# A change to a kernel

A Trainium2 kernel in raw Bass. Each change is traced through the code before it is run; then its result is given, and at the end why.

## The inputs

From the reference program:

~~~python
D_MODEL = 1024
BATCH = 1
SEQ = 512
DEPTH = 1
HEAD_DIM = 64
GROUP_WIDTH = D_MODEL // 4
MIX_WIDTH = 4 * GROUP_WIDTH
N_GROUP_HEADS = GROUP_WIDTH // HEAD_DIM
SHORT_CONV_K = 3
DSWA_CONFIGS = ((128, 1), (512, 4), (2048, 16))
POOL_WINDOWS = (2, 4, 8, 16)
POOL_GROUP = GROUP_WIDTH // len(POOL_WINDOWS)
ROPE_THETA = 500000.0
ROPE_DIM = HEAD_DIM // 4
Q_BLOCK = 128
MEM_LEN = 256
XA_HEADS = 4
XA_HEAD_DIM = D_MODEL // XA_HEADS
D_FF = ((8 * D_MODEL // 3 + 127) // 128) * 128
FFN_CONV_K = 3
RMS_EPS = 1e-6
NEG_INF = -1e30
FORGET_BIAS_INIT = 3.0
N_IN = 3 * GROUP_WIDTH + 3 * GROUP_WIDTH + 3 * GROUP_WIDTH + N_GROUP_HEADS + GROUP_WIDTH
N_MIXERS = 2
N_HYENA_LAYERS = (DEPTH + N_MIXERS - 1) // N_MIXERS
N_NA_LAYERS = DEPTH // N_MIXERS
GRID_W = 64
HY_SHORT_CONV = 3
HY_EMB_DIM = 33
HY_N_BANDS = (HY_EMB_DIM - 1) // 2
HY_FILTER_WIDTH = 64
HY_FAST_DECAY_PCT = 0.3
HY_SLOW_DECAY_PCT = 1.5
HY_DECAY_TARGET = 1e-2
NA_HEADS = 16
NA_KH = 8
NA_KW = 16
def setup_inputs(seed=0):
    out = dict(first_inputs(seed))
    for name, value in second_inputs(seed + 1).items():
        if name != "x":
            out[name + "_2"] = value
    return out
def setup_inputs(seed=0):
    import zlib
    import numpy as np
    out = dict(_drawn_inputs(seed))
    spreads = {}
    factors = {'b_forget': 64.0,
     'pool_scale': 5.553,
     'g_xa': 8.0,
     'g_mem': 8.0,
     'g_ffn': 3.406,
     'norm_mix_2': 3.19,
     'norm_ffn_2': 13.656,
     'norm_final_2': 23.158,
     'hy_b_in_2': 3.112,
     'hy_conv_b_2': 3.36,
     'hy_f_b1_2': 8.0,
     'hy_f_b2_2': 8.0,
     'hy_f_b3_2': 8.0,
     'hy_f_freq_2': 8.0,
     'hy_b_out_2': 27.577}
    for name, (base, spread) in spreads.items():
        noise = np.random.default_rng([zlib.crc32(name.encode()), seed]).standard_normal(out[name].shape)
        drawn = base * np.exp(spread * noise) if base else spread * noise
        out[name] = __import__('jax').numpy.asarray(drawn.astype(out[name].dtype))
    for name, factor in factors.items():
        out[name] = (out[name] * factor).astype(out[name].dtype)
    return out
~~~

## The kernel

This version passes the check below. Parts that the changes do not touch are left out, as marked.

~~~python
from contextlib import ExitStack
import concourse.bass as bass
import numpy as np
from concourse import mybir
F32 = mybir.dt.float32
F32R = mybir.dt.float32r
I32 = mybir.dt.int32
ACT = mybir.ActivationFunctionType
ALU = mybir.AluOpType
AX = mybir.AxisListType
P = 128
D = 1024
T = 512
M = 256
KT = D // P
NT = T // P
HD = 64
FF = 2816
FT = FF // P
FFN_GROUPS = (8, 8, 6)
# ... lines 21 to 28 left out
PI_IN = 3.1415925
HALF_PI = float(np.float32(np.pi / 2))
# ... lines 31 to 37 stand in the diff
n_pairs = 0
for name, pairs in SECTIONS:
    FIRST[name] = n_pairs
    n_pairs += pairs
PAIRS = n_pairs
VEC = {}
# ... lines 44 to 48 left out
    VEC[name] = n_cols
    n_cols += cols
VECS = n_cols
MLP_JOB = (2, 8, 12)
def program(nc, a):
    with ExitStack() as ctx:
        base = 16512
        def at(name, shape, dt, offset):
            return nc.alloc_sbuf_tensor_at(name, shape, dt, offset=base + offset)
        def sem(name):
            return ctx.enter_context(nc.semaphore(name))
        KB = 1024
        h = at("h", [P, KT, T], F32, 0)
        op_hi = [at("opA_hi", [P, KT, T], F32R, 16 * KB), at("opB_hi", [P, KT, T], F32R, 48 * KB)]
        op_lo = [at("opA_lo", [P, KT, T], F32R, 32 * KB), at("opB_lo", [P, KT, T], F32R, 64 * KB)]
# ... lines 64 to 67 left out
        vecs = at("vecs", [P, VECS], F32, o); o += 4 * ((VECS + 7) // 8 * 8)
        ident = at("ident", [P, P], F32, o); o += 512
        ones = at("ones", [P, P], F32, o); o += 512
        rstd = at("rstd", [P, T], F32, o); o += 2048
# ... lines 72 to 83 left out
        filter_norm = at("filter_norm", [P, 8], F32, o); o += 32
        gvec_first = at("gvec_first", [P, KT], F32, o); o += 32
        c1 = (o + 31) // 32 * 32
# ... lines 87 to 123 left out
        bias = at("bias", [P, T], F32, c2 + 8 * KB)
# ... lines 125 to 128 left out
        z_pad = at("z_pad", [P, 2, 2, 520], F32, c1)
        conv = at("conv", [P, 2, 2, T], F32, c1 + 9 * KB)
        s_feat = at("s_feat", [P, KT, T], F32, c1 + 18 * KB)
# ... lines 132 to 137 stand in the diff
        g_dram = nc.dram_tensor("g_dram", [2, 4, P, 2 * T], F32, kind="Internal").ap()
        x_in = [sem(f"x_in{i}") for i in range(4)]
        raw_in = [sem("raw_in0"), sem("raw_in1")]
        vecs_in, small_in, mem_in = sem("vecs_in"), sem("small_in"), sem("mem_in")
        tri_in, pool_in, late_in, mask_in, x_again = (sem(n) for n in (
            "tri_in", "pool_in", "late_in", "mask_in", "x_again"))
        g_out = [sem("g_out0"), sem("g_out1")]
        g_back = [sem("g_back0"), sem("g_back1")]
        hi_ready, lo_ready = sem("hi_ready"), sem("lo_ready")
        chunk_done, bank_read = sem("chunk_done"), sem("bank_read")
        made_ones = sem("made_ones")
        next_hi, next_lo, squared, summed = sem("next_hi"), sem("next_lo"), sem("squared"), sem("summed")
        norm_sum, norm_mean, norm_root, norm_rstd = sem("norm_sum"), sem("norm_mean"), sem("norm_root"), sem("norm_rstd")
# ... lines 151 to 161 left out
        bcast_done, bcast_read = sem("bcast_done"), sem("bcast_read")
        vt_done, vt_read = sem("vt_done"), sem("vt_read")
        gen_done, gen_exp, gen_taps, gen_abs, gen_fold, gen_hi, gen_lo = (sem(n) for n in (
            "gen_done", "gen_exp", "gen_taps", "gen_abs", "gen_fold", "gen_hi", "gen_lo"))
        decay_abs, fnorm_done, fnorm_read, g_staged = (sem(n) for n in ("decay_abs", "fnorm_done", "fnorm_read", "g_staged"))
        tapped, conved, gated, act_prod, act_hi, act_lo = (sem(n) for n in (
            "tapped", "conved", "gated", "act_prod", "act_hi", "act_lo"))
        hz_bias, hz_tap, hz_done = sem("hz_bias"), sem("hz_tap"), sem("hz_done")
        st_done, st_hi, st_lo = sem("st_done"), sem("st_hi"), sem("st_lo")
# ... lines 171 to 181 stand in the diff
            start, tiles = (SCORE_AT[u % 4], u % 4 + 1) if u < 32 else (M * (u % 4), M // P)
            return scores[:, start:start + tiles * P]
        class Steps:
            def __init__(self, eng, counter):
                self.eng, self.counter, self.n, self.origin = eng, counter, 0, None
            def link(self, ins):
                ins.then_inc(self.counter, 1)
                self.n += 1
                self.eng.wait_ge(self.counter, self.n if self.origin is None else self.origin + self.n)
            def start(self, i, per):
                self.origin, self.per, self.before = i * per, per, self.n
            def end(self, count):
                assert self.n - self.before == self.per, (self.n - self.before, self.per)
                self.origin, self.n = None, self.before + count * self.per
# ... lines 196 to 207 left out
        def _(pool):
# ... lines 209 to 250 left out
            pool.wait_ge(gen_exp, 16)
            pool.wait_ge(gen_done, 8)
# ... lines 253 to 258 stand in the diff
            def load_spectrum(n):
                pool.dma_start(g_spec[:, n % 2].rearrange("p a t -> p (a t)"), g_dram[n // 4, n % 4]).then_inc(g_back[n % 2], 16)
            load_spectrum(0)
            load_spectrum(1)
            for n in range(8):
                t = spec[:, n % 2]
                pool.wait_ge(spec_mul, n + 1)
# ... lines 266 to 270 left out
        def _(act):
            A = nc.scalar
            def split_hi(m, p, first=False):
                act.wait_ge(raw_in[p], 16 * m + 16)
                if not first:
                    act.wait_ge(chunk_done, 4 * m + (2 * p - 2))
                A.copy(w_hi[:, p, :], raw[:, p, :]).then_inc(hi_ready, 1)
            def split_after(g):
                if g + 2 < PAIRS:
                    split_hi((g + 2) // 2, g % 2)
# ... lines 281 to 396 left out
                if u == 15:
                    exp_unit(16)
# ... lines 399 to 404 stand in the diff
                        if gname:
                            if tile is None:
                                hi = op_hi[dst][:, bass.ds(d + j, 1), :].rearrange("p a t -> p (a t)")
                                g = (gvec_first[:, bass.ds(d + j, 1)] if gname == "gvec_first" else
                                     vecs[:, bass.ds(d + (VEC[gname] + j), 1)])
                            else:
                                hi = op_hi[dst][:, tile, :]
                                g = vec(gname, tile)
                            A.activation(hi, h[:, bass.ds(d + j, 1), :].rearrange("p a t -> p (a t)"), ACT.Copy,
                                         scale=g).then_inc(next_hi, 1)
                        A.activation(sq[:, j, :], h[:, bass.ds(d + j, 1), :].rearrange("p a t -> p (a t)"),
                                     ACT.Square).then_inc(squared, 1)
                        if gname == "gvec_first":
                            A.activation(sq_next[:, j, :], h[:, bass.ds(d + j, 1), :].rearrange("p a t -> p (a t)"), ACT.Square,
                                         scale=vecs[:, bass.ds(d + (VEC["g_final"] + j), 1)]).then_inc(squared_next, 1)
# ... lines 420 to 432 stand in the diff
                act.wait_ge(masked, 32 + u + 1)
                A.activation(unit_scores(32 + u), ps[:, 4 + u % 2, 0:M], ACT.Exp, scale=-1.0,
                             bias=low[:, u:u + 1], accum_out=total[:, u:u + 1]).then_inc(exped, 1)
# ... lines 436 to 452 left out
            def ffn_up(section, count, base_tiles, gated_only):
                with act.Fori(0, count // 2) as i:
                    for p in range(2):
                        m = FIRST[section] // 2 + i
# ... lines 457 to 475 stand in the diff
                    for p in range(2):
                        split_hi(FIRST[section] // 2 + i + 1, p)
            for g in range(3):
                ffn_up(f"up1_{g}", FFN_GROUPS[g], 8 * g, 0)
                if g < 2:
                    ffn_down(f"down1_{g}")
# ... lines 482 to 529 stand in the diff
                if g < 2:
                    ffn_down(f"down2_{g}")
# ... lines 532 to 538 left out
        def _(dve):
            V = nc.vector
            S = Steps(dve, vstep)
            def split_lo(m, p):
                dve.wait_ge(hi_ready, 2 * m + (p + 1))
                V.tensor_tensor(w_lo[:, p, :], raw[:, p, :], w_hi[:, p, :].bitcast(F32), ALU.subtract).then_inc(lo_ready, 1)
            def split_after(g):
                if g + 2 < PAIRS:
                    split_lo((g + 2) // 2, g % 2)
            def product(c):
                dve.wait_ge(chunk_done, c + 1)
# ... lines 550 to 564 left out
            def lo_part(out, src, hi):
                return V.tensor_tensor(out, src, hi.bitcast(F32), ALU.subtract)
# ... lines 567 to 829 left out
            def tail(first, gname, dst, isq, iop, bias_name=None, unroll=False):
                S.link(V.memset(acc[:], 0.0))
                if gname == "gvec_first":
                    S.link(V.memset(acc_next[:], 0.0))
                def one(m, p, d, n):
# ... lines 835 to 847 stand in the diff
                            dve.wait_ge(next_hi, n + (8 * iop + j + 1))
                            V.scalar_tensor_tensor(op_lo[dst][:, bass.ds(d + j, 1), :].rearrange("p a t -> p (a t)"), hd, g,
                                                   op_hi[dst][:, bass.ds(d + j, 1), :].rearrange("p a t -> p (a t)").bitcast(F32),
                                                   ALU.mult, ALU.subtract).then_inc(next_lo, 1)
                        dve.wait_ge(squared, n + (8 * isq + j + 1))
                        V.tensor_tensor(acc[:], acc[:], sq[:, j, :], ALU.add).then_inc(summed, 1)
                        dve.wait_ge(summed, n + (8 * isq + j + 1))
                        if gname == "gvec_first":
                            dve.wait_ge(squared_next, n + (j + 1))
                            V.tensor_tensor(acc_next[:], acc_next[:], sq_next[:, j, :], ALU.add).then_inc(summed_next, 1)
                            dve.wait_ge(summed_next, n + (j + 1))
# ... lines 859 to 871 stand in the diff
            dve.wait_ge(x_again, 16)
            tail("w_out", "g_xa", 0, 1, 1)
# ... lines 874 to 900 left out
            S.link(V.tensor_tensor(gvec_first[:], vec("g_final", 0, 8), vec("norm_mix_2", 0, 8), ALU.mult))
# ... lines 902 to 929 left out
            def down(section):
# ... lines 931 to 938 left out
                dve.wait_ge(bank_read, 2 * FIRST[section] + 8)
# ... lines 940 to 945 left out
            dve.wait_ge(norm_sum, 4)
# ... lines 947 to 955 stand in the diff
            dve.wait_ge(norm_rstd, 6)
            V.memset(z_pad[:, :, :, 0:1], 0.0)
            S.link(V.memset(z_pad[:, :, :, 1 + T:2 + T], 0.0))
            hy_pairs = FIRST["hy_in"]
            def hy_conv(i, p, finish):
                m = hy_pairs // 2 + i
                for j in range(2):
                    product(4 * m + (2 * p + j))
                    V.tensor_tensor(z_pad[:, p, j, 1:1 + T], ps[:, 2 * p + j, :], rstd[:], ALU.mult).then_inc(bank_read, 1)
                split_lo(m + 1, p)
                for j in range(2):
                    f = 4 * i + (2 * p + j)
                    dve.wait_ge(hz_tap, f + 1)
                    S.link(V.scalar_tensor_tensor(conv[:, p, j, :], z_pad[:, p, j, 0:T],
                                                  vecs[:, bass.ds(f + VEC["hy_conv"], 1)], conv[:, p, j, :], ALU.mult, ALU.add))
                    finish(j, V.scalar_tensor_tensor, z_pad[:, p, j, 2:2 + T], vecs[:, bass.ds(f + (VEC["hy_conv"] + 48), 1)],
                           conv[:, p, j, :])
            with dve.Fori(0, 4) as i:
                S.start(i, 8)
                for p in range(2):
                    def into_s(j, stt, z, w, c):
                        S.link(stt(c, z, w, c, ALU.mult, ALU.add))
                        if j == 1:
                            V.tensor_tensor(s_feat[:, bass.ds(2 * i + p, 1), :].rearrange("p a t -> p (a t)"), conv[:, p, 0, :],
# ... lines 980 to 1051 stand in the diff
                    for p in range(2):
                        m = FIRST[section] // 2 + i
                        n = 2 * i + (base_tiles + p)
                        for j in range(2):
                            product(4 * m + (2 * p + j))
                            V.tensor_tensor(z_pad[:, p, j, 0:T], ps[:, 2 * p + j, :], rstd[:], ALU.mult).then_inc(bank_read, 1)
                        split_lo(m + 1, p)
                        dve.wait_ge(bank_read, 4 * m + (2 * p + 2))
# ... lines 1060 to 1067 stand in the diff
                    down(f"down2_{g}")
            tail("down2_2", None, None, 5, None, unroll=True)
# ... lines 1070 to 1074 left out
        def _(pe):
            W = nc.tensor
            def weight(part, p, j, k):
                return part[:, p, j * CHUNK + k * P:j * CHUNK + (k + 1) * P]
            def passes(out, w, x, start, stop):
                W.matmul(out, w[0], x[0], start=start, stop=False)
                W.matmul(out, w[0], x[1], start=False, stop=False)
                return W.matmul(out, w[1], x[0], start=False, stop=stop)
            def pair_ready(g):
                pe.wait_ge(lo_ready, g + 1)
            def chunk(p, j, x, out, ks=range(KT), n_k=KT, operand=None, count=0):
                for k in ks:
                    if operand is not None:
                        pe.wait_ge(operand, count + k + 1)
# ... lines 1089 to 1108 stand in the diff
                            chunk_norms(c)
                for c in range(wide, 4):
                    p, j = c // 2, c % 2
                    if j == 0:
                        pe.wait_ge(lo_ready, 2 * m + p + 1)
# ... lines 1114 to 1120 stand in the diff
                        for j in range(2):
                            pe.wait_ge(bank_read, 4 * m + (2 * p + j - 3))
                            chunk(p, j, x, ps[:, 2 * p + j, :], range(n_k), n_k).then_inc(chunk_done, 1)
            X = [(op_hi[0], op_lo[0]), (op_hi[1], op_lo[1])]
            def norm_matmul(isq, bank=7):
                pe.wait_ge(summed, 8 * isq + 8)
                W.matmul(ps[:, bank, :], ones[:], acc[:], start=True, stop=True).then_inc(norm_sum, 1)
# ... lines 1128 to 1252 left out
            def keys_broadcast(s):
                pe.wait_ge(gen_taps, s)
# ... lines 1255 to 1273 stand in the diff
            pe.wait_ge(misc_read, 21)
            qk_unit(0)
            qk_unit(1)
            pe.wait_ge(mem_lo, KT)
            for u, (s, i) in enumerate(UNITS):
# ... lines 1279 to 1321 left out
                if i == 3 and n == 3:
# ... lines 1323 to 1325 left out
                        pe.wait_ge(vt_read, 4)
                    for t in range(4):
# ... lines 1328 to 1334 stand in the diff
            pe.wait_ge(pv_lo, 4)
            pe.wait_ge(bank_read, 2 * FIRST["w_out"])
# ... lines 1337 to 1386 left out
                    x_pv(u - 2)
            pe.wait_ge(pv_lo, 20)
# ... lines 1389 to 1409 stand in the diff
                        pair_ready(g)
                    pe.wait_ge(y_lo, 8 * half + 2 * q + 2)
                    for f in range(2):
# ... lines 1413 to 1425 stand in the diff
    pos = np.arange(T)
    n_fft = 2 * T
# ... lines 1428 to 1470 left out
def chunk_of(w, tile, n_k=KT):
# ... lines 1472 to 1474 left out
def kernel(**inputs):
# ... lines 1476 to 1478 left out
    const = constants()
# ... lines 1480 to 1487 stand in the diff
        for j in range(4):
            chunks.append(np.concatenate([const[part][j * P:(j + 1) * P] for part in ("inv_re", "inv_im")], axis=1))
# ... lines 1490 to 1500 left out
    def ffn(left, right, down):
        for g in range(3):
# ... lines 1503 to 1505 left out
            take(down[8 * g * P:(8 * g + FFN_GROUPS[g]) * P], range(8), FFN_GROUPS[g])
# ... lines 1507 to 1515 stand in the diff
    hy_cols = lambda x: by_tile(x)[:, hy_order]
    cols = {name: by_tile(v[name][0]) for name in ("g_mix", "g_xa", "g_mem", "g_ffn", "norm_mix_2", "norm_ffn_2", "pool_scale")}
    cols["g_final"] = by_tile(v["g_final"])
# ... lines 1519 to 1524 left out
    cols["hy_skip"] = by_tile(v["hy_skip_2"][0])
    cols["hy_b_out"] = by_tile(v["hy_b_out_2"][0])
# ... lines 1527 to 1529 left out
    vecs = np.concatenate([cols[name] for name in VEC], axis=1)
    pool_w = np.zeros((P, 2, P), np.float32)
    for i in range(4):
        at = 64 * (i % 2)
# ... lines 1534 to 1556 left out
~~~

## The check

Each version is built for the chip and then run in the instruction-level simulator with its race detector on. The run must end, and the outputs must be finite and agree with the reference within bounds. A version can fail by a data race, a semaphore race, a deadlock, NaN or inf, wrong values, a read of memory that it has not written, or a refusal by the build. The simulator fills memory that was never written with NaN and refuses most reads of bytes that still belong to an earlier tile.

## Change 1, to the kernel above

~~~diff
--- before.py
+++ after.py
@@ -31,7 +31,8 @@
 SECTIONS = [("w_in", 10), ("k_mem", 4), ("dft_g0", 2), ("v_mem", 4), ("dft_g1", 2), ("w_out", 4), ("xq", 4), ("xo", 4)]
 for g in range(3):
     SECTIONS += [(f"up1_{g}", FFN_GROUPS[g]), (f"down1_{g}", 4)]
-SECTIONS += [("hy_in", 12), ("dft_s0", 2), ("idft_0", 2), ("dft_s1", 2), ("idft_1", 2), ("hy_out", 4)]
+SECTIONS += [("hy_in", 12), ("dft_s0", 2), ("dft_s1a", 1), ("idft_0", 2), ("dft_s1b", 1), ("idft_1", 2),
+             ("hy_out", 4)]
 for g in range(3):
     SECTIONS += [(f"up2_{g}", FFN_GROUPS[g]), (f"down2_{g}", 4)]
 FIRST = {}
@@ -132,8 +133,9 @@
         x0_feat = at("x0_feat", [P, KT, T], F32, c1 + 34 * KB)
         g_spec = at("g_spec", [P, 2, 2, T], F32, c1 + 9 * KB)
         spec = at("spec", [P, 2, 4, T], F32, c1 + 50 * KB)
-        sq_next = at("sq_next", [P, 2, T], F32, c1 + 18 * KB)
-        acc_next = at("acc_next", [P, T], F32, c1 + 22 * KB)
+        hy_tmp = at("hy_tmp", [P, 2, 2, T], F32, c1)
+        sq_next = at("sq_next", [P, 2, T], F32, c1 + 50 * KB)
+        acc_next = at("acc_next", [P, T], F32, c1 + 54 * KB)
         ps = ctx.enter_context(nc.psum_tensor("ps", [P, 8, T], F32))
         g_dram = nc.dram_tensor("g_dram", [2, 4, P, 2 * T], F32, kind="Internal").ap()
         x_in = [sem(f"x_in{i}") for i in range(4)]
@@ -171,11 +173,13 @@
         spec_mul, spec_sum, y_hi, y_lo = sem("spec_mul"), sem("spec_sum"), sem("y_hi"), sem("y_lo")
         squared_next, summed_next, gen_acc, acc_zero = sem("squared_next"), sem("summed_next"), sem("gen_acc"), sem("acc_zero")
         skip_s, hy_val, u_hi, u_lo = sem("skip_s"), sem("hy_val"), sem("u_hi"), sem("u_lo")
+        first_rstd, h2_scaled = sem("first_rstd"), sem("h2_scaled")
         h2_made, out_made, stored = sem("h2_made"), sem("out_made"), sem("stored")
         zeroed = sem("zeroed")
         block = ctx.enter_context(nc.Block())
         def vec(name, i=0, n=1):
             return vecs[:, VEC[name] + i:VEC[name] + i + n]
+        S_CHUNK = [2 * FIRST["dft_s0"] + j for j in range(4)] + [2 * FIRST[name] + j for name in ("dft_s1a", "dft_s1b") for j in range(2)]
         UNITS = [(s, i) for s in range(8) for i in range(NT)]
         SCORE_AT = [0, P, 3 * P, 6 * P]
         def unit_scores(u):
@@ -253,6 +257,14 @@
             pool.wait_ge(bcast_done, 4)
             pool.wait_ge(vt_done, 4)
             pool.dma_start(h[:], a["x_t"]).then_inc(x_again, 16)
+            pool.wait_ge(first_rstd, 1)
+            for k in range(KT):
+                nc.gpsimd.tensor_tensor(h[:, k, :], h[:, k, :], acc_next[:], ALU.mult).then_inc(h2_scaled, 1)
+            pool.wait_ge(h2_scaled, KT)
+            for k in range(KT):
+                nc.gpsimd.tensor_tensor(h[:, k, :], h[:, k, :], vec("g_final", k).to_broadcast([P, T]), ALU.mult
+                                        ).then_inc(h2_made, 1)
+            pool.wait_ge(h2_made, KT)
             for p in range(2):
                 pool.wait_ge(g_out[p], 64)
             pool.wait_ge(hz_done, 16)
@@ -399,6 +411,8 @@
             def tail(first, gname, dst, isq, iop, unroll=False):
                 def two(m, p, d, n):
                     for j in range(2):
+                        if j == 1 and p == 0 and not (unroll and 2 * m + 2 >= PAIRS):
+                            split_hi(m + 1, p)
                         act.wait_ge(bank_read, 4 * m + (2 * p + j + 1))
                         act.wait_ge(summed, n + (j - 1 + 8 * isq))
                         tile = d + j if isinstance(d, int) else None
@@ -420,13 +434,15 @@
                 if unroll:
                     for q in range(4):
                         two((FIRST[first] + q) // 2, q % 2, 2 * q, 2 * q)
-                        split_after(FIRST[first] + q)
+                        if q % 2:
+                            split_after(FIRST[first] + q)
                 else:
                     with act.Fori(0, 2) as i:
                         for p in range(2):
                             m = FIRST[first] // 2 + i
                             two(m, p, 4 * i + 2 * p, 4 * i + 2 * p)
-                            split_hi(m + 1, p)
+                            if p:
+                                split_hi(m + 1, p)
             tail("w_out", "g_xa", 0, 1, 1)
             root(2)
             def exp_x(u):
@@ -457,19 +473,20 @@
                         n = 2 * i + (base_tiles + p)
                         if not gated_only:
                             for j in range(2):
+                                if j == 1:
+                                    split_hi(m + 1, p)
                                 act.wait_ge(bank_read, 4 * m + (2 * p + j + 1))
                                 A.activation(conv[:, p, j, :], z_pad[:, p, j, 2:2 + T], ACT.Copy,
                                              scale=vecs[:, bass.ds(2 * i + (VEC["ffconv"] + 2 * 2 * FT + j * FT + base_tiles + p), 1)]
                                              ).then_inc(tapped, 1)
-                            split_hi(m + 1, p)
                             act.wait_ge(conved, n + 1)
                             A.activation(conv[:, p, 1, :], conv[:, p, 1, :], ACT.Silu).then_inc(gated, 1)
                         else:
-                            act.wait_ge(bank_read, 4 * m + (2 * p + 2))
+                            act.wait_ge(bank_read, 4 * m + (2 * p + 1))
                             A.activation(conv[:, p, 0, :], z_pad[:, p, 0, 0:T], ACT.Silu).then_inc(gated, 1)
                             split_hi(m + 1, p)
                         act.wait_ge(act_prod, n + (FT * gated_only + 1))
-                        A.copy(op_hi[1 - gated_only][:, bass.ds(2 * i + p, 1), :].rearrange("p a t -> p (a t)"),
+                        A.copy(op_hi[1][:, bass.ds(2 * i + p, 1), :].rearrange("p a t -> p (a t)"),
                                conv[:, p, 0, :] if not gated_only else conv[:, p, 1, :]).then_inc(act_hi, 1)
             def ffn_down(section):
                 with act.Fori(0, 2) as i:
@@ -482,48 +499,65 @@
             tail("down1_2", "gvec_first", 0, 3, 3, unroll=False)
             root(4)
             root(5)
-            with act.Fori(0, 6) as i:
+            def hy_taps(i, p):
+                m = FIRST["hy_in"] // 2 + i
+                for j in range(2):
+                    if j == 1:
+                        split_hi(m + 1, p)
+                    f = 4 * i + (2 * p + j)
+                    act.wait_ge(bank_read, 4 * m + (2 * p + j + 1))
+                    A.activation(z_pad[:, p, j, 1:1 + T], z_pad[:, p, j, 1:1 + T], ACT.Identity,
+                                 bias=vecs[:, bass.ds(f + VEC["hy_b_in"], 1)]).then_inc(hz_bias, 1)
+                    act.wait_ge(hz_bias, f + 1)
+                    A.activation(conv[:, p, j, :], z_pad[:, p, j, 1:1 + T], ACT.Identity,
+                                 scale=vecs[:, bass.ds(f + (VEC["hy_conv"] + 24), 1)],
+                                 bias=vecs[:, bass.ds(f + VEC["hy_conv_b"], 1)]).then_inc(hz_tap, 1)
+            with act.Fori(0, 4) as i:
                 for p in range(2):
-                    m = FIRST["hy_in"] // 2 + i
-                    for j in range(2):
-                        f = 4 * i + (2 * p + j)
-                        act.wait_ge(bank_read, 4 * m + (2 * p + j + 1))
-                        A.activation(z_pad[:, p, j, 1:1 + T], z_pad[:, p, j, 1:1 + T], ACT.Identity,
-                                     bias=vecs[:, bass.ds(f + VEC["hy_b_in"], 1)]).then_inc(hz_bias, 1)
-                        act.wait_ge(hz_bias, f + 1)
-                        A.activation(conv[:, p, j, :], z_pad[:, p, j, 1:1 + T], ACT.Identity,
-                                     scale=vecs[:, bass.ds(f + (VEC["hy_conv"] + 24), 1)],
-                                     bias=vecs[:, bass.ds(f + VEC["hy_conv_b"], 1)]).then_inc(hz_tap, 1)
-                    split_hi(m + 1, p)
-            for n in range(8):
-                act.wait_ge(st_done, n + 1)
-                A.copy(op_hi[0][:, n, :], ps[:, 4 + n % 4, :]).then_inc(st_hi, 1)
-            for half in range(2):
-                for j in range(4):
-                    n = 4 * half + j
-                    for r in range(2):
-                        act.wait_ge(spec_sum, 2 * n + r + 1)
-                        if half == 1:
-                            act.wait_ge(chunk_done, 2 * FIRST["idft_0"] + 4)
-                        A.copy(op_hi[1][:, 2 * j + r, :], spec[:, n % 2, 2 * r, :]).then_inc(y_hi, 1)
-                    if j % 2:
-                        split_after(FIRST[f"dft_s{half}"] + j // 2)
-                split_after(FIRST[f"idft_{half}"])
-                act.wait_ge(y_lo, 8 * half + 8)
-                def skip(c):
-                    if c % 4 >= 2:
-                        act.wait_ge(hy_val, c - 1)
-                    A.activation(spec[:, c % 2, 0, :], s_feat[:, c, :], ACT.Copy, scale=vec("hy_skip", c)).then_inc(skip_s, 1)
-                skip(4 * half)
-                skip(4 * half + 1)
-                split_after(FIRST[f"idft_{half}"] + 1)
-                for t in range(4):
-                    c = 4 * half + t
+                    hy_taps(i, p)
+            for q in range(4):
+                hy_taps(4 + q // 2, q % 2)
+                for n in (2 * q, 2 * q + 1):
+                    act.wait_ge(st_done, n + 1)
+                    A.copy(op_hi[1][:, n, :], ps[:, 4 + n % 4, :]).then_inc(st_hi, 1)
+            def spectrum_hi(n):
+                if n == 4:
+                    act.wait_ge(chunk_done, 2 * FIRST["idft_0"] + 4)
+                for r in range(2):
+                    act.wait_ge(spec_sum, 2 * n + r + 1)
+                    A.copy(op_hi[0][:, 2 * (n % 4) + r, :], spec[:, n % 2, 2 * r, :]).then_inc(y_hi, 1)
+            def skip(c):
+                if c >= 2:
+                    act.wait_ge(hy_val, c - 1)
+                A.activation(hy_tmp[:, c % 2, 0, :], s_feat[:, c, :], ACT.Copy, scale=vec("hy_skip", c)).then_inc(skip_s, 1)
+            def hyena_out_hi(half):
+                for c in range(4 * half, 4 * half + 4):
                     act.wait_ge(hy_val, c + 1)
-                    A.copy(op_hi[0][:, c, :], spec[:, c % 2, 1, :]).then_inc(u_hi, 1)
-                    if t < 2:
+                    A.copy(op_hi[1][:, c, :], hy_tmp[:, c % 2, 1, :]).then_inc(u_hi, 1)
+                    if c + 2 < 8:
                         skip(c + 2)
-            tail("hy_out", "norm_ffn_2", 1, 4, 4)
+            s0, s1a, i0, s1b, i1 = (FIRST[name] for name in ("dft_s0", "dft_s1a", "idft_0", "dft_s1b", "idft_1"))
+            spectrum_hi(0)
+            split_after(s0)
+            spectrum_hi(1)
+            spectrum_hi(2)
+            split_after(s0 + 1)
+            spectrum_hi(3)
+            split_after(s1a)
+            skip(0)
+            skip(1)
+            split_after(i0)
+            spectrum_hi(4)
+            spectrum_hi(5)
+            split_after(i0 + 1)
+            hyena_out_hi(0)
+            spectrum_hi(6)
+            split_after(s1b)
+            spectrum_hi(7)
+            split_after(i1)
+            hyena_out_hi(1)
+            split_after(i1 + 1)
+            tail("hy_out", "norm_ffn_2", 0, 4, 4)
             root(6)
             for g in range(3):
                 ffn_up(f"up2_{g}", FFN_GROUPS[g], 8 * g, 1)
@@ -835,13 +869,15 @@
                     for j in range(2):
                         product(4 * m + (2 * p + j))
                         hd = h[:, bass.ds(d + j, 1), :].rearrange("p a t -> p (a t)")
+                        if iop == 4:
+                            dve.wait_ge(h2_made, KT)
                         if bias_name:
                             V.scalar_tensor_tensor(hd, ps[:, 2 * p + j, :], vecs[:, bass.ds(d + (VEC[bias_name] + j), 1)], hd,
                                                    ALU.add, ALU.add).then_inc(bank_read, 1)
                         else:
                             V.tensor_tensor(hd, ps[:, 2 * p + j, :], hd, ALU.add).then_inc(bank_read, 1)
-                    for j in range(2):
-                        hd = h[:, bass.ds(d + j, 1), :].rearrange("p a t -> p (a t)")
+                        if j == 1 and p == 0 and not (unroll and 2 * m + 2 >= PAIRS):
+                            split_lo(m + 1, p)
                         if gname:
                             g = (gvec_first[:, bass.ds(d + j, 1)] if gname == "gvec_first" else
                                  vecs[:, bass.ds(d + (VEC[gname] + j), 1)])
@@ -859,13 +895,15 @@
                 if unroll:
                     for q in range(4):
                         one((FIRST[first] + q) // 2, q % 2, 2 * q, 2 * q)
-                        split_after(FIRST[first] + q)
+                        if q % 2:
+                            split_after(FIRST[first] + q)
                 else:
                     with dve.Fori(0, 2) as i:
                         for p in range(2):
                             m = FIRST[first] // 2 + i
                             one(m, p, 4 * i + 2 * p, 4 * i + 2 * p)
-                            split_lo(m + 1, p)
+                            if p:
+                                split_lo(m + 1, p)
             def norm(i):
                 dve.wait_ge(norm_sum, i - 1)
                 finish_norm(i, ps[:, 7, :])
@@ -947,9 +985,8 @@
             S.link(V.tensor_tensor(mean[:], ps[:, 6, :], rstd[:], ALU.mult))
             S.link(V.tensor_tensor(mean[:], mean[:], rstd[:], ALU.mult))
             V.tensor_scalar(mean[:], mean[:], 1.0 / D, EPS, ALU.mult, ALU.add).then_inc(norm_mean, 1)
-            for k in range(KT):
-                V.scalar_tensor_tensor(h[:, k, :], h[:, k, :], vec("g_final", k), rstd[:], ALU.mult, ALU.mult).then_inc(h2_made, 1)
-            dve.wait_ge(h2_made, KT)
+            S.link(V.tensor_copy(acc_next[:], rstd[:]))
+            V.engine_nop().then_inc(first_rstd, 1)
             dve.wait_ge(norm_root, 6)
             S.link(V.reciprocal(mean[:], mean[:]))
             V.tensor_tensor(rstd[:], rstd[:], mean[:], ALU.mult).then_inc(norm_rstd, 1)
@@ -980,72 +1017,83 @@
                                             conv[:, p, 1, :], ALU.mult).then_inc(hz_done, 1)
                     hy_conv(i, p, into_s)
                 S.end(4)
-            with dve.Fori(0, 2) as i:
-                S.start(i, 4)
-                for p in range(2):
-                    def into_x0(j, stt, z, w, c):
-                        stt(x0_feat[:, bass.ds(4 * i + (2 * p + j), 1), :].rearrange("p a t -> p (a t)"), z, w, c, ALU.mult,
-                            ALU.add).then_inc(hz_done, 1)
-                    hy_conv(i + 4, p, into_x0)
-                S.end(2)
-            for n in range(8):
-                dve.wait_ge(st_hi, n + 1)
-                lo_part(op_lo[0][:, n, :], ps[:, 4 + n % 4, :], op_hi[0][:, n, :]).then_inc(st_lo, 1)
+            for q in range(4):
+                def into_x0(j, stt, z, w, c):
+                    stt(x0_feat[:, 2 * q + j, :], z, w, c, ALU.mult, ALU.add).then_inc(hz_done, 1)
+                hy_conv(4 + q // 2, q % 2, into_x0)
+                for n in (2 * q, 2 * q + 1):
+                    dve.wait_ge(st_hi, n + 1)
+                    lo_part(op_lo[1][:, n, :], ps[:, 4 + n % 4, :], op_hi[1][:, n, :]).then_inc(st_lo, 1)
+            def spectrum_products(n):
+                b = 2 * (n % 2)
+                c = S_CHUNK[n]
+                product(c)
+                dve.wait_ge(g_back[n % 2], 16 * (n // 2 + 1))
+                if n >= 2:
+                    dve.wait_ge(y_hi, 2 * n - 2)
+                    dve.wait_ge(y_lo, 2 * n - 2)
+                gr, gi, t = g_spec[:, n % 2, 0, :], g_spec[:, n % 2, 1, :], spec[:, n % 2]
+                V.tensor_tensor(t[:, 0, :], ps[:, b, :], gr, ALU.mult)
+                V.tensor_tensor(t[:, 1, :], ps[:, b + 1, :], gi, ALU.mult)
+                V.tensor_tensor(t[:, 2, :], ps[:, b, :], gi, ALU.mult)
+                V.tensor_tensor(t[:, 3, :], ps[:, b + 1, :], gr, ALU.mult).then_inc(bank_read, 1)
+                dve.wait_ge(bank_read, c + 1)
+                if n % 4 == 0:
+                    S.link(V.tensor_copy(t[0:1, 2, :], t[0:1, 1, :]))
+                    V.memset(t[0:1, 3, :], 0.0)
+                    S.link(V.memset(t[0:1, 1, :], 0.0))
+                V.engine_nop().then_inc(spec_mul, 1)
             def spectrum_lo(n):
-                j = n % 4
                 for r in range(2):
                     dve.wait_ge(y_hi, 2 * n + r + 1)
-                    lo_part(op_lo[1][:, 2 * j + r, :], spec[:, n % 2, 2 * r, :], op_hi[1][:, 2 * j + r, :]).then_inc(y_lo, 1)
-            for half in range(2):
-                for j in range(4):
-                    c = 2 * FIRST[f"dft_s{half}"] + j
-                    b = 2 * (j % 2)
-                    n = 4 * half + j
-                    product(c)
-                    dve.wait_ge(g_back[n % 2], 16 * (n // 2 + 1))
-                    if n >= 2:
-                        dve.wait_ge(y_hi, 2 * n - 2)
-                        dve.wait_ge(y_lo, 2 * n - 2)
-                    if half and j < 2:
-                        dve.wait_ge(u_hi, 4)
-                        dve.wait_ge(u_lo, 4)
-                    gr, gi, t = g_spec[:, n % 2, 0, :], g_spec[:, n % 2, 1, :], spec[:, n % 2]
-                    V.tensor_tensor(t[:, 0, :], ps[:, b, :], gr, ALU.mult)
-                    V.tensor_tensor(t[:, 1, :], ps[:, b + 1, :], gi, ALU.mult)
-                    V.tensor_tensor(t[:, 2, :], ps[:, b, :], gi, ALU.mult)
-                    V.tensor_tensor(t[:, 3, :], ps[:, b + 1, :], gr, ALU.mult).then_inc(bank_read, 1)
-                    dve.wait_ge(bank_read, c + 1)
-                    if j == 0:
-                        S.link(V.tensor_copy(t[0:1, 2, :], t[0:1, 1, :]))
-                        V.memset(t[0:1, 3, :], 0.0)
-                        S.link(V.memset(t[0:1, 1, :], 0.0))
-                    V.engine_nop().then_inc(spec_mul, 1)
-                    if j:
-                        spectrum_lo(n - 1)
-                    if j % 2:
-                        split_after(FIRST[f"dft_s{half}"] + j // 2)
-                spectrum_lo(4 * half + 3)
-                split_after(FIRST[f"idft_{half}"])
-                split_after(FIRST[f"idft_{half}"] + 1)
+                    lo_part(op_lo[0][:, 2 * (n % 4) + r, :], spec[:, n % 2, 2 * r, :], op_hi[0][:, 2 * (n % 4) + r, :]
+                            ).then_inc(y_lo, 1)
+            def hyena_out(half):
+                dve.wait_ge(chunk_done, 2 * FIRST[f"idft_{half}"] + 4)
+                def low_of(c):
+                    dve.wait_ge(u_hi, c + 1)
+                    lo_part(op_lo[1][:, c, :], hy_tmp[:, c % 2, 1, :], op_hi[1][:, c, :]).then_inc(u_lo, 1)
+                    dve.wait_ge(u_lo, c + 1)
                 for t in range(4):
                     c = 4 * half + t
-                    dve.wait_ge(chunk_done, 2 * FIRST[f"idft_{half}"] + 4)
                     dve.wait_ge(skip_s, c + 1)
-                    if t >= 2:
-                        dve.wait_ge(u_hi, c - 1)
-                    y = spec[:, c % 2, 1, :]
-                    V.scalar_tensor_tensor(y, ps[:, t, :], filter_norm[:, c:c + 1], spec[:, c % 2, 0, :], ALU.mult,
+                    y = hy_tmp[:, c % 2, 1, :]
+                    V.scalar_tensor_tensor(y, ps[:, 4 + t, :], filter_norm[:, c:c + 1], hy_tmp[:, c % 2, 0, :], ALU.mult,
                                            ALU.add).then_inc(bank_read, 1)
                     dve.wait_ge(bank_read, 2 * FIRST[f"idft_{half}"] + t + 1)
                     V.tensor_tensor(y, y, x0_feat[:, c, :], ALU.mult).then_inc(hy_val, 1)
                     if t:
-                        dve.wait_ge(u_hi, c)
-                        lo_part(op_lo[0][:, c - 1, :], spec[:, (c - 1) % 2, 1, :], op_hi[0][:, c - 1, :]).then_inc(u_lo, 1)
-                        dve.wait_ge(u_lo, c)
-                c = 4 * half + 3
-                dve.wait_ge(u_hi, c + 1)
-                lo_part(op_lo[0][:, c, :], spec[:, c % 2, 1, :], op_hi[0][:, c, :]).then_inc(u_lo, 1)
-            tail("hy_out", "norm_ffn_2", 1, 4, 4, bias_name="hy_b_out")
+                        low_of(c - 1)
+                low_of(4 * half + 3)
+            s0, s1a, i0, s1b, i1 = (FIRST[name] for name in ("dft_s0", "dft_s1a", "idft_0", "dft_s1b", "idft_1"))
+            spectrum_products(0)
+            spectrum_products(1)
+            spectrum_lo(0)
+            split_after(s0)
+            spectrum_lo(1)
+            spectrum_products(2)
+            spectrum_products(3)
+            spectrum_lo(2)
+            split_after(s0 + 1)
+            spectrum_lo(3)
+            spectrum_products(4)
+            spectrum_products(5)
+            split_after(s1a)
+            split_after(i0)
+            dve.wait_ge(chunk_done, 2 * i0 + 4)
+            spectrum_lo(4)
+            spectrum_lo(5)
+            split_after(i0 + 1)
+            hyena_out(0)
+            spectrum_products(6)
+            spectrum_products(7)
+            spectrum_lo(6)
+            split_after(s1b)
+            spectrum_lo(7)
+            split_after(i1)
+            hyena_out(1)
+            split_after(i1 + 1)
+            tail("hy_out", "norm_ffn_2", 0, 4, 4, bias_name="hy_b_out")
             norm(6)
             def gate_up(section, count, base_tiles):
                 with dve.Fori(0, count // 2) as i:
@@ -1060,8 +1108,8 @@
                         dve.wait_ge(gated, n + (FT + 1))
                         V.tensor_tensor(conv[:, p, 1, :], conv[:, p, 0, :], z_pad[:, p, 1, 0:T], ALU.mult).then_inc(act_prod, 1)
                         dve.wait_ge(act_hi, n + (FT + 1))
-                        lo_part(op_lo[0][:, bass.ds(2 * i + p, 1), :].rearrange("p a t -> p (a t)"), conv[:, p, 1, :],
-                                op_hi[0][:, bass.ds(2 * i + p, 1), :].rearrange("p a t -> p (a t)")).then_inc(act_lo, 1)
+                        lo_part(op_lo[1][:, bass.ds(2 * i + p, 1), :].rearrange("p a t -> p (a t)"), conv[:, p, 1, :],
+                                op_hi[1][:, bass.ds(2 * i + p, 1), :].rearrange("p a t -> p (a t)")).then_inc(act_lo, 1)
             for g in range(3):
                 gate_up(f"up2_{g}", FFN_GROUPS[g], 8 * g)
                 if g < 2:
@@ -1089,20 +1137,20 @@
                     last = passes(out, (weight(w_hi, p, j, k), weight(w_lo, p, j, k)), (x[0][:, k, :], x[1][:, k, :]),
                                   k == 0, k == n_k - 1)
                 return last
-            def gemm(section, x, n_k=KT, operand=None, count=0, norms=(), wide=2):
+            def gemm(section, x, n_k=KT, operand=None, count=0, norms=(), wide=2, late=2, pairs=None, free=None):
                 def chunk_norms(at_chunk):
                     for c, which in norms:
                         if c == at_chunk:
                             norm_matmul(which)
                 m = FIRST[section] // 2
-                early = n_k - 2 if wide == 2 else n_k // 2
+                early = n_k - late
                 for part in (range(early), range(early, n_k)):
                     for c in range(wide):
                         p, j = c // 2, c % 2
                         if part[0] == 0:
                             if j == 0:
                                 pe.wait_ge(lo_ready, 2 * m + p + 1)
-                            pe.wait_ge(bank_read, 4 * m + c - 3)
+                            pe.wait_ge(bank_read, 4 * m + c - 3 if free is None else free)
                         last = chunk(p, j, x, ps[:, c, :], part, n_k, operand if c == 0 else None, count)
                         if part[0]:
                             last.then_inc(chunk_done, 1)
@@ -1114,7 +1162,7 @@
                     pe.wait_ge(bank_read, 4 * m + c - 3)
                     chunk(p, j, x, ps[:, c, :], range(n_k), n_k).then_inc(chunk_done, 1)
                     chunk_norms(c)
-                with pe.Fori(1, dict(SECTIONS)[section] // 2) as i:
+                with pe.Fori(1, (dict(SECTIONS)[section] if pairs is None else pairs) // 2) as i:
                     m = FIRST[section] // 2 + i
                     for p in range(2):
                         pe.wait_ge(lo_ready, 2 * m + (p + 1))
@@ -1255,19 +1303,17 @@
                 if s == 4:
                     pe.wait_ge(bank_read, 2 * FIRST["dft_g0"] + 4)
                 W.matmul(ps[:, 3, :], ident[0:4, s - 4:s - 3].to_broadcast([4, P]), c_row[:], start=True, stop=True).then_inc(bcast_done, 1)
-            def transform(section, x):
-                for j in range(4):
-                    g = FIRST[section] + j // 2
-                    c = 2 * FIRST[section] + j
+            def transform(tiles, chunks, x, before):
+                for j, c in zip(tiles, chunks):
+                    g = c // 2
                     if j % 2 == 0:
                         pair_ready(g)
-                    pe.wait_ge(bank_read, c - 1)
+                    pe.wait_ge(bank_read, c - before + 1)
                     for r in range(2):
                         for n in range(NT):
-                            t = x(j, n)
                             last = passes(ps[:, 2 * (j % 2) + r, :],
                                           (weight(w_hi, g % 2, j % 2, 4 * r + n), weight(w_lo, g % 2, j % 2, 4 * r + n)),
-                                          t, n == 0, n == NT - 1)
+                                          x(j, n), n == 0, n == NT - 1)
                     last.then_inc(chunk_done, 1)
             pe.wait_ge(roped, 4)
             pe.wait_ge(bank_read, 20)
@@ -1328,7 +1374,9 @@
                         last = W.matmul(ps[:, 3, t:t + 1], acc[:, t * P:(t + 1) * P], ones[:, 0:1], start=True, stop=True)
                     last.then_inc(fnorm_done, 1)
                     pe.wait_ge(fnorm_read, half + 1)
-                    transform(f"dft_g{half}", lambda j, n: (op_hi[0][:, 4 * (j // 2) + n, :], op_lo[0][:, 4 * (j // 2) + n, :]))
+                    first = 2 * FIRST[f"dft_g{half}"]
+                    transform(range(4), range(first, first + 4),
+                              lambda j, n: (op_hi[0][:, 4 * (j // 2) + n, :], op_lo[0][:, 4 * (j // 2) + n, :]), 2)
                     if half == 0:
                         keys_broadcast(4)
             pe.wait_ge(mix_lo, 4)
@@ -1389,21 +1437,35 @@
             gemm("xo", X[1])
             for g in range(3):
                 gemm(f"up1_{g}", X[0], operand=next_lo if g == 0 else None, count=16, norms=[(0, 2)] if g == 0 else ())
-                gemm(f"down1_{g}", X[1], n_k=FFN_GROUPS[g], operand=act_lo, count=8 * g)
-            gemm("hy_in", X[0], operand=next_lo, count=24, norms=[(0, 3)])
-            for n in range(8):
-                half, t = n // 4, n % 4
-                if n >= 4:
-                    pe.wait_ge(st_lo, n - 3)
-                for c in range(4):
-                    if t == 0:
-                        pe.wait_ge(hz_done, 4 * half + c + 1)
-                    last = W.transpose(ps[:, 4 + n % 4, c * P:(c + 1) * P], s_feat[:, 4 * half + c, t * P:(t + 1) * P], ident[:])
-                last.then_inc(st_done, 1)
-            for half in range(2):
-                pe.wait_ge(st_lo, 4 * half + 4)
-                transform(f"dft_s{half}", lambda j, n: (op_hi[0][:, 4 * half + n, :], op_lo[0][:, 4 * half + n, :]))
-                pe.wait_ge(bank_read, 2 * FIRST[f"idft_{half}"])
+                gemm(f"down1_{g}", X[1], n_k=FFN_GROUPS[g], operand=act_lo, count=8 * g, wide=4)
+            gemm("hy_in", X[0], operand=next_lo, count=24, norms=[(0, 3)], pairs=8)
+            for q in range(4):
+                g = FIRST["hy_in"] + 8 + q
+                pair_ready(g)
+                for j in range(2):
+                    c = 2 * g + j
+                    pe.wait_ge(bank_read, c - 3)
+                    chunk(g % 2, j, X[0], ps[:, c % 4, :]).then_inc(chunk_done, 1)
+                    n = 2 * q + j
+                    half, t = n // 4, n % 4
+                    pe.wait_ge(norm_rstd, 6)
+                    if n >= 4:
+                        pe.wait_ge(st_lo, n - 3)
+                    pe.wait_ge(hz_done, 4 * half + 4)
+                    for c in range(4):
+                        last = W.transpose(ps[:, 4 + n % 4, c * P:(c + 1) * P], s_feat[:, 4 * half + c, t * P:(t + 1) * P],
+                                           ident[:])
+                    last.then_inc(st_done, 1)
+            def forward_s(half, tiles, before):
+                if tiles[0] == 0:
+                    pe.wait_ge(st_lo, 4 * half + 4)
+                transform(tiles, [S_CHUNK[4 * half + j] for j in tiles],
+                          lambda j, n: (op_hi[1][:, 4 * half + n, :], op_lo[1][:, 4 * half + n, :]), before)
+            def inverse(half):
+                if half:
+                    pe.wait_ge(bank_read, 2 * FIRST["idft_0"] + 4)
+                else:
+                    pe.wait_ge(st_lo, 8)
                 for q in range(4):
                     g = FIRST[f"idft_{half}"] + q // 2
                     if q % 2 == 0:
@@ -1413,13 +1475,18 @@
                         at_f = slice((q % 2) * CHUNK + f * T, (q % 2) * CHUNK + (f + 1) * T)
                         for c in range(4):
                             cs = slice(c * P, (c + 1) * P)
-                            last = passes(ps[:, c, :], (op_hi[1][:, 2 * q + f, cs], op_lo[1][:, 2 * q + f, cs]),
+                            last = passes(ps[:, 4 + c, :], (op_hi[0][:, 2 * q + f, cs], op_lo[0][:, 2 * q + f, cs]),
                                           (w_hi[:, g % 2, at_f], w_lo[:, g % 2, at_f]), q == f == 0, q == 3 and f == 1)
                     last.then_inc(chunk_done, 1)
-            gemm("hy_out", X[0], operand=u_lo, count=0, wide=4)
+            forward_s(0, (0, 1, 2, 3), 2)
+            forward_s(1, (0, 1), 2)
+            inverse(0)
+            forward_s(1, (2, 3), 6)
+            inverse(1)
+            gemm("hy_out", X[1], operand=u_lo, wide=4, late=4, free=S_CHUNK[7] + 1)
             for g in range(3):
-                gemm(f"up2_{g}", X[1], operand=next_lo if g == 0 else None, count=32, norms=[(0, 4)] if g == 0 else ())
-                gemm(f"down2_{g}", X[0], n_k=FFN_GROUPS[g], operand=act_lo, count=FT + 8 * g)
+                gemm(f"up2_{g}", X[0], operand=next_lo if g == 0 else None, count=32, norms=[(0, 4)] if g == 0 else ())
+                gemm(f"down2_{g}", X[1], n_k=FFN_GROUPS[g], operand=act_lo, count=FT + 8 * g, wide=4)
             norm_matmul(5)
 def constants():
     f64 = np.float64
@@ -1480,8 +1547,8 @@
     chunks = []
     def take(w, tiles, n_k=KT):
         chunks.extend(chunk_of(w, i, n_k) for i in tiles)
-    def forward():
-        for j in range(4):
+    def forward(tiles=range(4)):
+        for j in tiles:
             both = [const[part][:, j * P:(j + 1) * P].reshape(NT, P, P).transpose(1, 0, 2).reshape(P, NT * P) for part in ("re", "im")]
             chunks.append(np.concatenate(both, axis=1))
     def inverse():
@@ -1507,9 +1574,11 @@
     ffn(v["w_up"][0][:, :FF], v["w_up"][0][:, FF:], v["w_down"][0])
     hy_order = [t for i in range(8) for t in (16 + i, 8 + i)] + list(range(8))
     take(v["hy_w_in_2"][0], hy_order)
-    for _ in range(2):
-        forward()
-        inverse()
+    forward()
+    forward((0, 1))
+    inverse()
+    forward((2, 3))
+    inverse()
     take(v["hy_w_out_2"][0], range(8))
     ffn(v["ffn_w_gate_2"][0], v["ffn_w_up_2"][0], v["ffn_w_down_2"][0])
     weights = np.stack(chunks).reshape(PAIRS, 2, P, CHUNK).transpose(0, 2, 1, 3).reshape(PAIRS, P, 2 * CHUNK)
~~~

### Trace

1. Hunks in order.
 - SECTIONS: dft_s1 is split into dft_s1a (1 pair) and dft_s1b (1), with idft_0 between; the pair total is unchanged.
 - Buffers: hy_tmp [P,2,2,T] at c1 (8 KB); sq_next and acc_next move from c1+18/22 KB to c1+50/54 KB, inside spec.
 - Semaphores first_rstd and h2_scaled; S_CHUNK list.
 - Pool scales h by acc_next and g_final, after x_again.
 - ACT/DVE tails: split_hi/split_lo for p==0 move between j=0 and j=1; DVE merges its two j loops and waits h2_made when iop==4.
 - ffn_up: split_hi earlier; gated_only waits bank_read one lower; operand set is always 1.
 - ACT/DVE hyena rescheduled; operands swap between sets 0 and 1; inverse goes to banks 4-7.
 - norm(5): DVE copies rstd to acc_next, then signals Pool.
 - PE: gemm gains late, pairs and free; transform takes tiles and chunks; hy_in is 8 pairs in gemm plus 4 by hand.
 - Host: chunk order matches the new sections.

2. Pair indices. w_in 0, k_mem 10, dft_g0 14, v_mem 16, dft_g1 20, w_out 22, xq 26, xo 30, up1_0 34, down1_0 42, up1_1 46, down1_1 54, up1_2 58, down1_2 64, hy_in 68, dft_s0 80, s1a 82, idft_0 83, s1b 85, idft_1 86, hy_out 88. S_CHUNK = 160..163, 164, 165, 170, 171. The host emits forward (4 chunks), (0,1), inverse (4), (2,3), inverse: 160-163, 164-165, 166-169, 170-171, 172-175. These agree. hy_out begins at an even pair.

3. Weight slots. transform uses `g % 2` and `j % 2`; s1a pair 82 takes slot 0, idft_0 takes 83 (slot 1) and 84 (slot 0), s1b 85 slot 1. inverse uses `g % 2`. Consistent.

4. Refill order on ACT: split_after(80) splits 82, then 81→83, 82→84, 83→85, 84→86, 85→87, 86→88, 87→89. DVE runs the same sequence. split_hi(m,p) waits `chunk_done, 4m+2p-2`: pair 84 (m=42,p=0) needs 166, so chunks through 165, which is s1a finished. In DVE, spectrum_products(4),(5) precede split_after(s1a). In ACT, split_after(s1a) comes after spectrum_hi(3). No cycle appears.

5. Pair 85 needs chunk_done 168, meaning idft_0 chunks 166 and 167. PE inverse(0) waits st_lo 8 and, on left-out lines, y_lo 2q+2, up to 8. y_lo 8 comes from spectrum_lo(3), issued before products(4). ACT skip(0), skip(1) come before split_after(i0); they write hy_tmp at c1..c1+8 KB, over z_pad. z_pad is [2,2,520] fp32 = 8320 bytes. Its last reader is DVE's into_x0 for q=3, before st_lo 8. ACT has passed spec_sum, which follows products on DVE after `hz_done`, but is completion known? spec_mul for n=0 follows product(160), where PE waited st_lo 4 only; transposes for n=7 waited `hz_done, 4*half+4` = 8. By skip(0), ACT has waited spec_sum 8. Pool's `pool.wait_ge(hz_done, 16)` precedes load_spectrum, and spec_sum follows g_back, so hz_done 16 is transitive. That closes z_pad and conv.

6. g_spec lies at c1+9..17 KB over conv; Pool waits hz_done 16 for that. s_feat stands at c1+18..34 KB. spec at c1+50..66 KB is now shared with acc_next (54..56) and sq_next (50..54). Is acc_next still read by Pool when spec is written? Pool writes spec sums itself after its own h2_made wait, and loads the spectrum after; DVE writes spec only after g_back. Closed. x0_feat is c1+34..50 KB, with no overlap.

7. acc_next is written by tail down1_2 (memset then adds) at the new place. Is anything else live at c1+50..56 KB during the first FFN? z_pad and conv end at c1+17 KB; other aliases are tiles of earlier phases whose readers finished before. Left-out buffers cannot be checked; from the first FFN on, spec's region was unused until the spectrum. The norm matmul reading acc_next (norm_sum 4) ends before `V.tensor_copy(acc_next[:], rstd[:])`, since DVE waits norm_sum 4 and norm_mean follows. PE reads acc_next for bank 6 probably; norm_sum 4 is its completion.

8. Pool reading h. Does `first_rstd` order other h users? tail down1_2: ACT reads h for op_hi and squares; DVE waited on squared and next_hi for all j in tail, so DVE's engine_nop follows. DVE's own STT reads of h into op_lo: next_lo must be complete. The last STT increments next_lo; PE's norm consumed summed, not next_lo. DVE issues in order; does completion hold? Later DVE ops wait on `summed` of the add issued after the STT on the same FIFO queue, so the STT completes earlier in pipeline order. The former code wrote h on DVE itself. Pool's wait on first_rstd comes after an S.link of a later DVE instruction; the Trainium skill gives VectorE a strict FIFO.

9. Is rstd correct when copied? Was rstd at this point the first norm's rstd? The removed line multiplies h by g_final and rstd, at the same point, before `norm_rstd`. Same value. `engine_nop` is used already for spec_mul. Operand `vec(...).to_broadcast([P,T])` on GpSimd tensor_tensor is an SBUF step-0 pattern; PE uses to_broadcast on an AP already. Pool pass two waits h2_scaled KT. Good.

10. h2_made waits: tail hy_out DVE waits h2_made KT, Pool inc 8 total. ACT reads h after bank_read. Good. Does Pool block anything between? Pool's first_rstd follows x_again; Pool previously sat at g_out waits there. The weight loads of raw would be elsewhere, since hz_done 16 already blocked Pool.

11. PE by-hand hy_in: gemm with pairs=8 covers pairs 68..75, chunks 136..151. q=0: g=76, c=152, `bank_read, 149`: chunk 148 drained. Then transposes into bank 4 wait norm_rstd 6 and hz_done 4. Bank 6/7 norm reads end by norm_rstd 6. n=4 waits st_lo 1. DVE: hy_conv q=0 needs product(152),(153). PE issues chunk 152, transposes 0 (hz_done 4, available), chunk 153. Then q=2, n=4 waits st_lo 1, from q=0 on DVE. ACT hy_taps(q) calls split_hi(m+1,p) between j=0 and j=1, waiting chunk_done 4(m+1)+2p-2.

12. That split needs testing: m=34+i, p: needs 4m+2p+2, meaning both chunks of pair 2m+p done. ACT waits with j=1 not drained: can PE finish chunk j=1? For p=0, j=1: PE chunk c=4m+1 needs bank_read c-3, earlier chunks. Fine. In DVE hy_conv, split_lo, which waits hi_ready, comes after both products; ACT has only taken j=0's bank_read, satisfied. Fine in the by-hand part too: PE's transposes between j=0 and j=1 need hz_done 8 for n=4.. only from the s loop, which incremented 8. n=4 needs st_lo 1, DVE q=0, already past.

13. ACT tail, p==0 split: DVE order is product j=0, j=0 op work, product j=1, split_lo, j=1 op work. ACT: j=0 work, split_hi, j=1. DVE j=0 waits next_hi and squared for j=0, given before ACT's split. Good. For `wide=2` first pairs PE needs no split. p=1: split after both, both sides. In unroll: q=0 guard splits m+1,p=0 in the tail, q odd split_after. For down2_2, q=2 has m+1 beyond PAIRS: skipped on both.

14. ffn_up: ACT split_hi between j=0 and j=1; gate_up DVE waits bank_read, then gated; split_lo precedes. The gated ACT wait `4*m + (2*p + 1)` covers j=0, whose z_pad alone is read; right. First-FFN ACT waits only j=0's bank_read before the split; split_lo on DVE needs hi_ready; the DVE code there is left out but a split after products is plausible with chunk_done.

15. gemm wide=4 for down with late=2: n_k=6 or 8, early range non-empty. `operand if c == 0` waits act_lo count+k+1. During early, wide=4 waits bank_read 4m+c-3 up to 4m, all prior up chunks drained: c=3 needs bank_read 4m. The prior up tiles' drains do not depend on down. But pair 2m+1 weights need lo_ready 2m+2: split after pair 2m-1's chunks, done. No cycle. Fori(1, 2) covers the remaining pairs.

16. transform before=2 for chunks 160..165: waits c-1; bank pair of c-2. Does chunk 160's bank 0 clear of hy_in chunk 156? bank_read 159 covers chunks to 158, while j=0 uses banks 0,1 (156,157); j=1 waits 160. Chunk 170 with before=6 waits 165, i.e. S_CHUNK 164 drained; 171 waits 166. But bank_read for hyena_out(0) adds 4 after 166, so 165/166 are all S drains. Right. For s1b chunk 164: wait 163; fine.

17. inverse(0) banks 4-7: transposed data read via st_lo 8. inverse(1): bank_read 2*83+4=170, after hyena_out(0). products(6),(7): bank_read waits c+1 = 171,172. DVE count: 166 + 4 = 170, then 171, 172, then hyena_out(1) waits 172+t+1. Consistent. hy_out free=172, banks 0-3; u_lo waits order the operand; following chunks wait 4m+c-3 with m=44: Fori i=1, 180-3=177 upward; 176 drained by then.

18. op set 0 halves: spectrum_hi(4) waits chunk_done 170, all idft_0. op_lo[0] likewise by DVE. spec slots: products(4) needs y_hi 6, y_lo 6: satisfied. products(6) waits y_hi 10, y_lo 10. ACT spectrum_hi(4) precedes hyena_out_hi(0), good. hyena_out writes op set 1 columns c=0..3, holding transposed s for half 0, read by forward_s(0), done. c=4..7: op_hi[1] half 1 read by s1b; hyena_out(1) follows inverse(1). hyena_out_hi(0) writes only 0..3. hy_tmp pacing: skip(c+2) at c+2<8 follows u_hi copy c and waits hy_val; skip(c+2) writes slot [c%2,0], read by c's scalar_tensor_tensor before hy_val. DVE writes slot [c%2,1] for c+2: needs u_hi c+1 read; low_of(c) waited u_hi. Closed by low_of(c-1) preceding c+1.

19. op set 0 for hy_out tail next operands: idft_1 finished reading. op set 1 first written in hyena st_hi: down1_2's reads finished, as norm_rstd 6 is waited by PE transposes after. Op set 1 in up2 act_hi: hy_out reading set 1 ends before up2 chunks in PE order. up2 reads set 0; down2 reads set 1, next group's act_hi guarding against down2 readers by chunk_done of later up chunks, PE in order.

20. Pool: the load for n+2 stands on left-out lines after the spec_mul wait. DVE `g_back` reuse unchanged. The riskiest access is Pool's scaling of h against DVE's op_lo reads, closed by first_rstd behind the linked DVE copy; the spec/acc_next overlap is closed by Pool's h2_made wait before load_spectrum. Nothing printed fails, so a pass is forecast, with residual doubt over left-out aliases at c1+50 KB.

Verdict before the run: it passes the check (chance of passing: 72 in 100).

### Result

The version passed the check.

## Why change 1 passed

A near version failed with a data race:

~~~text
RaceCondition: Single-core race (core 0)
WRITE(s_feat_118) without proper synchronization with prior op READ(acc_next_124) which is Pool instruction #71, but this WRITE is only synchronized with Pool instructions through #58.
Prior Instruction I-283 :  PL TensorTensor out=[dt.float32@h_49_set+3584:[[4096, 128], [1, 512]]] in=[dt.float32@h_49_set+3584:[[4096, 128], [1, 512]], dt.float32@acc_next_124_set:[[512, 128], [1, 512]]] op=AluOpType.mult  update:S[h2_scaled]++1
[cut]
~~~

From that version to this one:

~~~diff
--- before.py
+++ after.py
@@ -135,6 +135,6 @@
         spec = at("spec", [P, 2, 4, T], F32, c1 + 50 * KB)
         hy_tmp = at("hy_tmp", [P, 2, 2, T], F32, c1)
-        sq_next = at("sq_next", [P, 2, T], F32, c1 + 18 * KB)
-        acc_next = at("acc_next", [P, T], F32, c1 + 22 * KB)
+        sq_next = at("sq_next", [P, 2, T], F32, c1 + 50 * KB)
+        acc_next = at("acc_next", [P, T], F32, c1 + 54 * KB)
         ps = ctx.enter_context(nc.psum_tensor("ps", [P, 8, T], F32))
         g_dram = nc.dram_tensor("g_dram", [2, 4, P, 2 * T], F32, kind="Internal").ap()
@@ -265,4 +265,5 @@
                 nc.gpsimd.tensor_tensor(h[:, k, :], h[:, k, :], vec("g_final", k).to_broadcast([P, T]), ALU.mult
                                         ).then_inc(h2_made, 1)
+            pool.wait_ge(h2_made, KT)
             for p in range(2):
                 pool.wait_ge(g_out[p], 64)
~~~

The riskiest move is making Pool, not DVE, scale `h`, reading `acc_next` while DVE goes on into `hy_conv`. `first_rstd` orders only Pool behind DVE's copy. No printed DVE wait between that copy and the `s_feat` writes concerns Pool: `h2_made` comes in the `iop == 4` tail, `g_back` in `spectrum_products`.

In the near version `acc_next` sat at c1+22..24 KB, inside `s_feat` (c1+18..34 KB), on tile 2, which `into_s` writes at i=1, p=0. The message names that pair: a WRITE of `s_feat` against Pool #71, the multiply of `h` tile 7 (offset 3584) by `acc_next`, with the WRITE synchronized only through #58. The rule, from the message, is that a write must be ordered after an earlier read of the same bytes.

The passing version puts `acc_next` at c1+54..56 KB, inside `spec` (c1+50..66 KB). DVE first writes `spec` after `dve.wait_ge(g_back[n % 2], ...)`. Pool issues `load_spectrum` only after `pool.wait_ge(h2_scaled, KT)`, so the eight reads are complete. The added `h2_made` wait is not what orders those reads.

Before the change, the removed lines had DVE scale `h` itself, with `rstd`, so Pool did not read `acc_next` for it.

On a chip. No chip run of this version is shown, and a pass in the simulator leaves that open.

The trace in hindsight. Step 6 decided it: `acc_next` now lies in `spec`, and DVE reaches `spec` through `g_back`. It lists `s_feat` at c1+18..34 KB but does not say the old `acc_next` address lay inside it.

Steps 6 and 20 credit the `h2_made` wait; `pool.wait_ge(h2_scaled, KT)` already completes the `acc_next` reads.

Step 5 puts the `y_lo` wait of `inverse` on left-out lines; the kernel prints it, as `pe.wait_ge(y_lo, 8 * half + 2 * q + 2)`.

Step 16 has one false label: "s1b chunk 164". Chunk 164 belongs to dft_s1a; dft_s1b has 170 and 171. The wait of 163 for chunk 164 is right.

Steps 6 (Pool writing the spectrum sums), 7 ("probably", "unused until the spectrum") and 14 ("plausible") rest on left-out lines. For the simulator, the pass settles the doubt about aliases at c1+50 KB.

To carry over. When an elementwise job moves to another engine, check which later writers reuse the bytes of the operand it reads, and whether each of them waits, directly or through a chain such as `h2_scaled` to `g_back`, on that engine's completion.
